# A change to a kernel

A Trainium2 kernel in raw Bass. Each change is traced through the code before it is run; then its result is given, and at the end why.

## The inputs

From the reference program:

~~~python
D_MODEL = 1024
BATCH = 1
SEQ = 256
DEPTH = 2
GRID_W = 64
CTX_LEN = 256
D_MIX = D_MODEL
HEAD_DIM = 64
CONV_CH = D_MIX // 4
CONV_K = 3
ATT_HEADS = D_MIX // 2 // HEAD_DIM
ATT_KV_HEADS = 2
ATT_GROUP = ATT_HEADS // ATT_KV_HEADS
WINDOW = 128
BLOCK = 128
GLA_HEADS = D_MIX // 4 // HEAD_DIM
GLA_DK = HEAD_DIM
GLA_DV = HEAD_DIM
GLA_RANK = 16
GLA_NORMALIZER = 16.0
GLA_CHUNK = 32
D_FF = ((8 * D_MODEL + 3 * 256 - 1) // (3 * 256)) * 256
N_MOD = 6
ROPE_BASE = 10000.0
EPS = 1e-6
COL_SIZES = (CONV_CH, CONV_CH, CONV_CH,
             ATT_HEADS * HEAD_DIM, ATT_KV_HEADS * HEAD_DIM, ATT_KV_HEADS * HEAD_DIM,
             GLA_HEADS * GLA_DK, GLA_HEADS * GLA_DK, GLA_HEADS * GLA_DV, GLA_HEADS * GLA_DV,
             2 * GLA_RANK)
N_IN = sum(COL_SIZES)
COL_SPLITS = tuple(int(v) for v in np.cumsum(COL_SIZES)[:-1])
N_MEM = 256
MLSTM_HEADS = 4
MLSTM_HEAD_DIM = D_MODEL // 16
MLSTM_WIDTH = MLSTM_HEADS * MLSTM_HEAD_DIM
MLSTM_CHUNK = 64
MLSTM_CONV = 4
def setup_inputs(seed=0):
    out = dict(first_inputs(seed))
    for name, value in second_inputs(seed + 1).items():
        if name != "x":
            out[name + "_2"] = value
    return out
def setup_inputs(seed=0):
    import zlib
    import numpy as np
    out = dict(_drawn_inputs(seed))
    spreads = {}
    factors = {'attn_sink': 3.886,
     'gla_norm_g': 3.989,
     'mlstm_b_i_2': 51.435,
     'conf_ln_b_2': 3.094,
     'norm_xattn_w_2': 3.54,
     'norm_final_w_2': 8.481,
     'mlstm_norm_w_2': 3.621}
    for name, (base, spread) in spreads.items():
        noise = np.random.default_rng([zlib.crc32(name.encode()), seed]).standard_normal(out[name].shape)
        drawn = base * np.exp(spread * noise) if base else spread * noise
        out[name] = __import__('jax').numpy.asarray(drawn.astype(out[name].dtype))
    for name, factor in factors.items():
        out[name] = (out[name] * factor).astype(out[name].dtype)
    return out
~~~

## The kernel

This version passes the check below. Parts that the changes do not touch are left out, as marked.

~~~python
from contextlib import ExitStack
import numpy as np
import concourse.bass as bass
from concourse import mybir
F32 = mybir.dt.float32
F32R = mybir.dt.float32r
U8 = mybir.dt.uint8
ALU = mybir.AluOpType
ACT = mybir.ActivationFunctionType
AX = mybir.AxisListType
P = 128
D = 1024
KT = D // P
T = 256
TT = T // P
EPS = 1e-6
DEPTH = 2
FF = 2816
FT = FF // P
# ... lines 20 to 26 left out
MOD_PIECES = 6 * D // 256
# ... lines 28 to 33 left out
    at, n = {}, 0
# ... lines 35 to 43 left out
        at[name, 0] = (n, n + width)
# ... lines 45 to 47 left out
CONST = {}
N_CONST = 0
for _name, _w in (("mean", P), ("pair", 2), ("ident", P), ("head_mean", P), ("tri", P), ("tri_r", P), ("ones", P),
# ... lines 51 to 64 left out
def split_place(s):
    kinds = stream_kinds()
    at = [n for n, kind in enumerate(kinds) if kind == "split"]
    return at[s] if s < len(at) else s - len(at) + len(kinds)
def build(nc, A, y_out):
    with ExitStack() as ctx:
        place = {"at": -(-nc.sbuf_base // 32) * 32}
        def sb(name, shape, dt=F32, over=None):
            n = int(np.prod(shape[1:])) * (1 if dt == U8 else 4)
            at = place[over] if over else place["at"]
            if not over:
                place[name] = at
# ... lines 77 to 87 stand in the diff
        ring = sb("ring", [P, SLOTS, PIECE])
        ring_lo = sb("ring_lo", [P, SLOTS, PIECE], F32R, over="ring")
        ring_hi = sb("ring_hi", [P, SPLITS, PIECE], F32R)
        cst = sb("cst", [P, N_CONST])
        vec = sb("vec", [P, N_VEC])
        lvl_mask = sb("lvl_mask", [P, LEVELS, P], U8)
        gate_w = sb("gate_w", [64, DEPTH, 256])
        modT = sb("modT", [P, DEPTH, 48, 2])
        a1 = sb("a1", [P, DEPTH, 2, KT, 2])
        c_in = sb("c_in", [P, KT * 2])
        c_mat = sb("c_mat", [P, KT, 32])
        rows_a = sb("rows_a", [P, 16, 256], over="a_hi")
        sc = sb("sc", [P, 96])
        overflow = sb("overflow", [P, 1], mybir.dt.int32)
        assert place["at"] <= nc.sbuf_usable_end
        psum = ctx.enter_context(nc.psum_tensor("psum", [P, 8, 512], F32))
        bank = [psum[:, i, :] for i in range(8)]
        Zt = Z[:, :].rearrange("p (f n) -> p f n", n=2 * T)
        hflat = hT[:, :, :].rearrange("p a b -> p (a b)")
        mixflat = mixT[:, :, :].rearrange("p a b -> p (a b)")
        def const(name, lo=0, hi=None):
            a, b = CONST[name]
            return cst[:, a + lo:(b if hi is None else a + hi)]
# ... lines 111 to 114 left out
        def sem(name):
            if name not in sems:
                sems[name] = ctx.enter_context(nc.semaphore(name))
            return sems[name]
        def await_next(e, name, n=1):
            k = seen[e.engine, name] = seen.get((e.engine, name), 0) + n
            e.wait_ge(sem(name), k)
# ... lines 122 to 125 left out
        def link(e, ins):
            name = f"own_{str(e.engine).split('.')[-1]}"
            ins.then_inc(sem(name), 1)
            await_next(e, name)
# ... lines 130 to 136 left out
        stream = {"n": 0, "s": 0, "release": False}
        splits, wanted = {}, {}
        LOOP = 2 * FFN_PIECES
        def piece_slot(pe, it=0):
            n, s = stream["n"], stream["s"]
            stream["n"] += 1
            stream["s"] += 1
            pe.wait_ge(sem("piece_split"), s + 1 + it * LOOP)
            return ring_hi[:, s % SPLITS, :], ring_lo[:, n % SLOTS, :]
# ... lines 146 to 150 left out
        def split_ahead(e, who, more=1, it=0, upto=None):
            wanted[who] = wanted.get(who, AHEAD) + more
            end = wanted[who] if upto is None else min(wanted[who], upto)
            for s in range(splits.get(who, 0), end):
                n = split_place(s)
                raw, hi, lo = ring[:, n % SLOTS, :], ring_hi[:, s % SPLITS, :], ring_lo[:, n % SLOTS, :]
                if who == "act":
# ... lines 158 to 160 left out
                    e.activation(hi, raw, ACT.Copy).then_inc(sem("piece_rounded"), 1)
# ... lines 162 to 165 left out
        def mm(pe, *args, last_of=None, **kw):
            ins = pe.matmul(*args, **kw)
            if last_of:
                ins.then_inc(sem(last_of), 1)
            elif stream["release"]:
                ins.then_inc(sem("piece_used"), 1)
                stream["release"] = False
            return ins
# ... lines 174 to 177 left out
        def pe_products(pe, groups, ready, who=None, late=None, at=range(4), inside=lambda k: None, before=lambda g: None):
# ... lines 179 to 181 left out
            def term(g, k):
# ... lines 183 to 185 left out
                for i, (w, a) in enumerate(((hi, 0), (hi, 1), (lo, 0))):
                    last = k == len(terms) - 1 and i == 2
                    mm(pe, bank[at[g % 4]][:, 0:n], stationary(w, a), moving(w, a), start=k == 0 and i == 0, stop=last,
                       last_of=f"product_in_{whose(g, who)}" if last else None)
# ... lines 190 to 212 left out
        def take_products(e, me, groups, who=None, between=lambda g: None, upto=None, at=range(4)):
            for g, (_, rows_, n, evs, held) in enumerate(groups):
# ... lines 215 to 221 left out
                for ev in evs:
                    if ev[0] == "copy":
                        _, out, scale, a, b = ev
# ... lines 225 to 245 left out
        def h(part, k, a, b):
            return (h_lo if part else a_hi)[:, k, a:b]
        def mix(part, k, a, b):
            return (mix_lo if part else a_hi)[:, k, a:b]
        def copy(out, n, scale=1.0):
            return [("copy", out, scale, 0, n)]
        def feature_major(outs, a, b, scale=1.0, rows_=P):
# ... lines 253 to 258 left out
        def token_major(outs, first=0, lo=0, n=256, held="new"):
# ... lines 260 to 267 left out
        def pe_norm(pe, n0, n1):
            for k in range(KT):
                await_next(pe, "squared")
                mm(pe, bank[0][:, n0:n1], const("mean"), hT[:, k, n0:n1], start=k == 0, stop=k == KT - 1,
                   last_of="mean_square" if k == KT - 1 else None)
        def pe_mean(pe, b, tiles, n0, n1, last_of="mean_square"):
            sq = base(pe, "squared")
            for k in tiles:
# ... lines 276 to 279 left out
                mm(pe, bank[b][:, n0:n1], const("mean"), hT[:, k, n0:n1], start=k == tiles[0], stop=k == tiles[-1],
                   last_of=last_of if k == tiles[-1] else None)
            advance(pe, "squared", KT)
        def act_square(act, k, n0, n1, gains=None):
# ... lines 284 to 312 left out
        def act_rms(act, b, n0, n1):
# ... lines 314 to 316 left out
            act.activation(rs, rs, ACT.Exp, scale=-0.5).then_inc(sem("inverse_rms"), 1)
# ... lines 318 to 353 left out
        def dve_later_half(dve, segment, first):
            def step(g):
                if first <= g < first + KT:
                    dve_norm_tile(dve, [segment], g - first)
                if first < g <= first + KT:
                    dve_rest_tile(dve, [segment], g - first - 1, "late_split")
            return step
        rs_last = hT[:, 0, T:2 * T]
        def pe_last_norm(pe, pre):
            for k in range(KT):
                if k % 2 == 0:
                    pe.wait_ge(sem("last_squared"), 4 * (pre == "o") + k // 2 + 1)
                mm(pe, bank[2][:, 0:T], const("mean"), hT[:, k, 0:T], start=k == 0, stop=k == KT - 1,
                   last_of="last_mean" if k == KT - 1 else None)
        def act_last_norm(act, pre):
            act.preload_act_table_set("natural_log")
            for b in range(4):
                act.wait_ge(sem(pre + "_x_added"), N_EXP * 4 + b + 1)
                act.activation(hT[:, 2 * b:2 * b + 2, 0:T], xT[:, 2 * b:2 * b + 2, 0:T], ACT.Square)\
# ... lines 373 to 375 left out
            act.activation(rs_last, rs_last, ACT.Exp, scale=-0.5).then_inc(sem("last_root"), 1)
        def dve_last_norm(dve, pre):
            dve.wait_ge(sem("last_root"), 1 + (pre == "o"))
            for k in range(KT):
                ins = dve.scalar_tensor_tensor(hT[:, k, 0:T], xT[:, k, 0:T], v("final2", 0, k, k + 1), rs_last,
                                               ALU.mult, ALU.mult)
                if k % 4 == 3:
                    ins.then_inc(sem("y_ready"), 1)
        def act_split_mix(act, tiles, n):
            for k in tiles:
                act.activation(a_hi[:, k, 0:n], mixT[:, k, 0:n], ACT.Copy).then_inc(sem("mix_rounded"), 1)
        def dve_split_mix(dve, tiles, n):
            for k in tiles:
                await_next(dve, "mix_rounded")
# ... lines 390 to 409 stand in the diff
            for k in range(KT):
                await_next(pe, ready)
                for f in range(2):
                    for half in range(2):
# ... lines 414 to 420 stand in the diff
                between(f)
            for q in range(2 * FT):
                half, f = divmod(q, FT)
                if q % 4 == 0:
                    w = piece_slot(pe, )
# ... lines 426 to 435 stand in the diff
            act.preload_act_table_set("silu_and_others")
            for f in range(FT + 1):
                if f < FT:
# ... lines 439 to 450 stand in the diff
                split_ahead(act, "act")
                if j in (FT // 4 + 1, FT // 2 - 1):
                    half = int(j > FT // 4 + 1)
                    for q in range(4 * half, 4 * half + 4):
                        act.wait_ge(sem("down_added"), run * 8 + q + 1)
                        act_square(act, q, off, off + T, gains)
        def dve_ffn(dve, run, off, gains, upto=4, n1=None, between=lambda f: None):
            n1 = off + T if n1 is None else n1
# ... lines 459 to 471 stand in the diff
                if j == FT // 4 + 1:
                    for k in range(1, 4):
                        dve_sum_squares(dve, k, off, n1, k + 1 == upto)
# ... lines 475 to 480 stand in the diff
                    dve.scalar_tensor_tensor(x, ps, gains(q), x, ALU.mult, ALU.add).then_inc(sem("down_added"), 1)
            for k in range(4, upto):
                dve_sum_squares(dve, k, off, n1, k + 1 == upto)
            advance(dve, "squared", KT)
        BUF, TURN, MIX = 3, 2, 3
        def s_buf(pair, i, e):
            b = 2 * (i % BUF) + e
            return hflat[:, b * 514:(b + 1) * 514] if pair["sinks"] else hT[:, b, 0:T]
        def pt_buf(pair, j, e):
            b = 2 * (j % 2) + e
# ... lines 491 to 495 left out
        def pe_attention(pe, pairs, between=lambda i: None):
# ... lines 497 to 499 left out
            for i in range(n + MIX):
                if i < n:
# ... lines 502 to 506 left out
                    for j in range(len(p["scores"][0])):
                        for e in range(2):
                            l, r, m = p["scores"][e][j]
                            last = j == len(p["scores"][0]) - 1
                            mm(pe, bank[(6 if p["apart"] else 0) + e][:, 0:m], l, r, start=j == 0, stop=last,
                               last_of=("decays_in" if p["apart"] else "scores") if last else None)
                    if i >= 1 and p["apart"]:
                        pe.wait_ge(sem("scores_read"), s_rd + 2 * i)
                    for e in range(2 if p["apart"] else 0):
                        l, r = p["apart"][e]
                        mm(pe, bank[e][:, 0:p["nk"]], l, r, start=True, stop=True, last_of="scores")
# ... lines 518 to 546 left out
        def act_attention(act, pairs, between=lambda i: None):
            n = len(pairs)
            nm, td, mx, sk = (base(act, x) for x in ("neg_max", "turned", "mixed", "sink_put"))
            for i in range(n + MIX):
                if i < n:
# ... lines 552 to 555 left out
                    for e in range(2):
                        neg = cols(i, NEG_MAX)[:, e:e + 1]
                        if p["apart"]:
                            s = s_buf(p, i, e)[:, 0:p["nk"]]
                            act.activation(s, s, ACT.Exp, bias=neg).then_inc(sem("exps"), 1)
# ... lines 561 to 670 left out
        lr_ones = Zt[0:64, 17, :]
        def lrT(d):
            return Zt[32 * d:32 * d + 16, 17, :]
        def pe_mod_piece(pe, m):
# ... lines 675 to 677 left out
            for k in range(KT):
                q = slice(k % 4 * 32, k % 4 * 32 + 32)
                mm(pe, bank[6 + m % 2][q, 0:256], c_mat[:, k, :], w[:, k * 256:(k + 1) * 256], start=k < 4, stop=k >= 4,
                   last_of="mod_sums" if k == KT - 1 else None)
            stream["release"] = True
# ... lines 683 to 688 left out
        def act_mod_rows(act, m):
            act.wait_ge(sem("mod_sums"), m + 1)
            act.activation(mod_row(m), bank[6 + m % 2][:, 0:256], ACT.Copy).then_inc(sem("mod_rows"), 1)
        def pe_mod_columns(pe, ms):
            pe.wait_ge(sem("mod_rows"), ms.stop)
            for m in ms:
                for j in range(2):
                    mm(pe, bank[7][:, 256 + 4 * m + 2 * j:258 + 4 * m + 2 * j], mod_row(m)[:, j * P:(j + 1) * P],
                       const("pair"), start=True, stop=True, last_of="mod_columns" if m == ms.stop - 1 and j == 1 else None)
        def dve_mod_take(dve, first, n):
            layer, p = divmod(first, MOD_PIECES)
            link(dve, dve.tensor_tensor(modT[:, layer, 2 * p:2 * (p + n), :],
# ... lines 701 to 707 stand in the diff
                    ins = dve.scalar_tensor_tensor(a1[:, layer, i, :, :], modT[:, layer, lo:lo + 8, :], 1.0,
                                                   v(name, layer).unsqueeze(2).to_broadcast([P, KT, 2]),
                                                   ALU.add, ALU.mult)
                    link(dve, ins)
        IN_HEADS = (range(EARLY, EARLY + 12), range(MOD_PIECES + EARLY, MOD_PIECES + EARLY + 4))
        IN_LEVELS = (range(IN_HEADS[0].stop, MOD_PIECES + EARLY), range(IN_HEADS[1].stop, 2 * MOD_PIECES))
        def pe_first(pe):
# ... lines 715 to 723 left out
        def act_first(act):
            act.wait_ge(sem("c_in"), 16)
            act.wait_ge(sem("c_cleared"), 1)
            act.activation(c_mat[:, :, 0:2], c_in[:, :].rearrange("p (k s) -> p k s", s=2), ACT.Silu)\
# ... lines 728 to 777 left out
        def act_in_steps(act, layer):
            def step(g):
                if g in (GATES_IN + 1, GATES_IN + 2):
                    act_log_sigmoid(act, Z[:, 1024 * (g - GATES_IN - 1):1024 * (g - GATES_IN)])
                if g == TURNS + 1:
                    await_next(act, "values_turned")
                    act.activation(tok[:, :].rearrange("p (t n) -> p t n", t=4)[:, :, 0:P],
                                   bank[7].rearrange("p (t n) -> p t n", t=4), ACT.Copy).then_inc(sem("values_taken"), 1)
# ... lines 786 to 822 left out
        HALVES = (slice(0, HD), slice(HD, P))
        def b1_pairs(layer):
            pairs = []
            for s in range(2 if layer == 0 else 1):
                for t in range(4):
                    for q in range(TT):
# ... lines 829 to 836 left out
                        pairs.append(dict(apart=None, nk=nk, mask=mask, init=sinks, sinks=sinks,
# ... lines 838 to 840 left out
                            place=[(r, slice(0, P)) for r in HALVES], out=mixT[:, 2 + t, at]))
# ... lines 842 to 851 left out
        gO = psum[:, 0:2, :].rearrange("p b (u c n) -> p c (b u) n", u=2, c=2)
# ... lines 853 to 857 left out
        def pe_gla_gates(pe, layer):
            for t in range(4):
                for d in range(2):
                    ps = bank[4 + 2 * d + t // 2][:, (t % 2) * 256:(t % 2 + 1) * 256]
                    at = slice(32 * d, 32 * d + 17)
                    mm(pe, ps, lr_ones[at, t * P:(t + 1) * P], gate_w[at, layer, :], start=True, stop=True,
                       last_of="gates" if t % 2 else None)
# ... lines 865 to 891 left out
        def dve_gla_logs(dve):
            for g, t_abs in gate_halves:
                link(dve, dve.tensor_scalar(g, g, 0.0, 1.0 / 16, ALU.min, ALU.mult))
            for g, t_abs in gate_halves:
                await_next(dve, "log1p")
                dve.scalar_tensor_tensor(g, t_abs, -1.0 / 16, g, ALU.mult, ALU.add).then_inc(sem("log_gates"), 1)
# ... lines 898 to 942 left out
        def act_gla_levels(act, layer):
            n = 2 * T if layer == 0 else T
            for l in range(LEVELS):
                for d in range(2):
                    await_next(act, "level_decay")
                    e = gE[d][:, :, 0:n]
                    act.activation(e, e, ACT.Exp).then_inc(sem("level_exp"), 1)
# ... lines 950 to 955 left out
                if l in (3, 4):
                    d = l - 3
                    act.activation(gQ[:, d, :, 0:n], gB[d][:, :, 0:n], ACT.Exp).then_inc(sem("query_exp"), 1)
# ... lines 959 to 966 left out
        def dve_gla_levels(dve, layer):
# ... lines 968 to 1018 left out
            first, end = batch(layer)
            await_next(dve, "mod_columns", len(IN_LEVELS[layer]) // 2 + 1)
            if layer == 0:
                dve_mod_take(dve, first, MOD_PIECES - first)
                first = MOD_PIECES
# ... lines 1024 to 1028 left out
        def pe_gla_out(pe, layer):
# ... lines 1030 to 1044 left out
            def step(b):
                await_next(pe, "keys_copied")
                for j in (2 * b, 2 * b + 1):
                    t = STEPS[j][1]
                    for c in range(2):
                        mm(pe, kv(j)[:, c * P:(c + 1) * P], gKt[:, j, c * P:(c + 1) * P],
                           tok[:, t * 384 + P + c * P:t * 384 + P + (c + 1) * P], start=True, stop=True,
                           last_of="state_step" if j % 2 and c == 1 else None)
# ... lines 1053 to 1061 left out
            first = base(pe, "state_first")
            own = base(pe, "state")
            uses = [(i, d) for i in range(3) for d in range(2) if ORDER[d][i + 1] in outs]
            for i, d in uses:
                t = ORDER[d][i + 1]
                if i == 0:
                    pe.wait_ge(sem("state_first"), first + d + 1)
                else:
                    pe.wait_ge(sem("state"), own + 2 * (i - 1) + d + 1)
                for c in range(2):
                    for r in range(2):
                        rr = slice(r * HD, (r + 1) * HD)
                        last = (i, d) == uses[-1] and c == 1 and r == 1
# ... lines 1075 to 1078 left out
        def act_gla_out(act, layer):
            split_ahead(act, "act", 0)
            for b in range(3):
                await_next(act, "keys_turned")
                act.activation(gKt[:, 2 * b:2 * b + 2, :].rearrange("p j n -> p (j n)"), bank[4 + b][:, :], ACT.Copy)\
                   .then_inc(sem("keys_copied"), 1)
            for d in range(2):
                await_next(act, "state_step")
                act.activation(gS[:, state(d, 0), :, :].rearrange("p c n -> p (c n)"), kv(2 * d), ACT.Copy)\
                   .then_inc(sem("state_first"), 1)
            advance(act, "state_step", 1)
        def dve_gla_out(dve, layer):
            n = 2 * T if layer == 0 else T
            def step(d, i):
                t = ORDER[d][i]
                j = STEPS.index((d, t))
                for c in range(2):
                    ins = dve.scalar_tensor_tensor(gS[:, state(d, i), c, :], gS[:, state(d, i - 1), c, :],
                                                   gD[:, d, t, c:c + 1], kv(j)[:, c * P:(c + 1) * P], ALU.mult, ALU.add)
                link(dve, ins)
                dve.nop().then_inc(sem("state"), 1)
# ... lines 1100 to 1105 left out
            split_ahead(dve, "dve", 1)
            await_next(dve, "state_step")
            for d in range(2):
                step(d, 2)
            dve_split_mix(dve, range(2, 6), n)
        gSq = hflat[:, 0:1024].rearrange("p (c n) -> p c n", c=2)
        gR = hflat[:, 1024:2048].rearrange("p (c n) -> p c n", c=2)
# ... lines 1113 to 1121 stand in the diff
            n = 2 * T if layer == 0 else T
# ... lines 1123 to 1147 stand in the diff
            res = []
            for d in range(KT):
                c = d % per_piece
                w_ = per_piece * P
                terms = [((lambda w, _, k=k, c=c: w[:, k * w_ + c * P:k * w_ + (c + 1) * P]),
                          (lambda _, p, k=k: mix(p, k, 0, n))) for k in tiles]
                evs = [("resid", xT[:, d, s * T:(s + 1) * T], gains(d, s), s * T, (s + 1) * T) for s in range(n // T)]
                res.append((terms, P, n, evs, "new" if c == 0 else "same"))
            return res
        UP = mixT[:, 0:5, :].rearrange("p a b -> p (a b)")[:, 0:4 * 259].rearrange("p (c n) -> p c n", c=4)
# ... lines 1158 to 1161 left out
        BH = Z[:, 18 * 512:18 * 512 + 1536].rearrange("p (h n) -> p h n", h=4)
# ... lines 1163 to 1174 left out
        def z2(i):
            return Zt[:, i, 0:T]
        def b2_groups(layer):
            g = feature_major([z2(8), z2(9)], 0, T)
            g += feature_major([z2(6), z2(7)], 0, T)
# ... lines 1180 to 1201 left out
        def pe_mixer(pe, layer):
            def step(g):
                if g == CONV:
                    w = whole_slot(pe)
                    pe.wait_ge(sem("shifted"), 256 * (layer + 1))
                    for c in range(2):
                        for m in range(8):
                            for q in range(4):
                                at = ((c * 4 + q) * 8 + m) * 32
                                mm(pe, bank[5][32 * q:32 * q + 32, c * T:(c + 1) * T], w[:, at:at + 32],
                                   CPS[:, c, q, 4 * m:4 * m + T], start=m == 0, stop=m == 7,
                                   last_of="conv_sums" if m == 7 and q == 3 else None)
# ... lines 1214 to 1219 left out
                if g == MEANS:
                    await_next(pe, "conv_out", 2)
                    for c in range(2):
                        mm(pe, bank[6][:, 0:T], const("mean"), z2(6 + c), start=c == 0, stop=c == 1,
                           last_of="ln_mean" if c == 1 else None)
                if g == VARS:
                    for c in range(2):
                        await_next(pe, "ln_squared")
                        mm(pe, bank[7][:, 0:T], const("mean"), z2(8 + c), start=c == 0, stop=c == 1,
                           last_of="ln_var" if c == 1 else None)
            return step
        def act_mixer(act, layer):
            def step(g):
# ... lines 1233 to 1241 left out
                if g == MEANS + 1:
                    for c in range(2):
                        await_next(act, "ln_centred")
                        act.activation(z2(8 + c), z2(6 + c), ACT.Square).then_inc(sem("ln_squared"), 1)
                if g == VARS:
                    await_next(act, "ln_var")
                    link(act, act.activation(rms2(0), bank[7][:, 0:T], ACT.Ln, bias=EPS, scale=4.0))
                    act.activation(rms2(0), rms2(0), ACT.Exp, scale=-0.5).then_inc(sem("ln_rms"), 1)
# ... lines 1250 to 1318 left out
        def dve_decay_columns(dve, j):
# ... lines 1320 to 1322 left out
            both = cst[:, CONST["ones"][0]:CONST["strict"][1]]
# ... lines 1324 to 1332 left out
        def fox_pairs():
            pairs = []
            for c in range(4):
                for q in range(TT):
                    nk, at = (q + 1) * P, slice(q * P, (q + 1) * P)
                    pairs.append(dict(apart=None, nk=nk, mask=causal(q), init=[3 * NEG] * 2, sinks=None,
# ... lines 1339 to 1341 left out
                        place=[(r, slice(0, P)) for r in HALVES], out=mixT[:, 4 + c, at]))
            return pairs
        def mlstm_pairs():
            pairs = []
            for c in range(2):
                for q in range(TT):
                    nk, at = (q + 1) * P, slice(q * P, (q + 1) * P)
                    pairs.append(dict(nk=nk, mask=causal(q), init=[FC[:, q, 2 * c + e:2 * c + e + 1] for e in range(2)],
# ... lines 1350 to 1352 left out
                        place=[(r, slice(0, P)) for r in HALVES], out=Zt[:, 6 + c, at]))
# ... lines 1354 to 1366 left out
        def dve_mix_step(dve, layer):
            def step(i):
                if i in (2, 3):
                    dve_split_mix(dve, (i,), T)
                c = (i - 7) // 2
                if i % 2 == 1 and 0 <= c < 4:
                    dve_split_mix(dve, (4 + c,), T)
# ... lines 1374 to 1401 stand in the diff
            for j in range(2):
                g += feature_major([z2(2 * j), z2(2 * j + 1)], 0, T, float(P) ** -0.5)
            for j in range(2):
                g += feature_major([z2(4 + 2 * j), z2(5 + 2 * j)], T, 2 * T)
            for j in range(2):
                g += token_major([tok[:, t * 768 + 256 * j:t * 768 + 256 * (j + 1)] for t in range(2)], 2)
            return g
        def x_pairs():
            return [dict(apart=None, nk=T, mask=const("masks", 128, 384), init=[3 * NEG] * 2, sinks=None,
                         scores=[[(Zt[:, h, q * P:(q + 1) * P], z2(4 + h), T)] for q in range(TT)],
                         v=[[tok[:, t * 768 + h * P:t * 768 + (h + 1) * P] for t in range(2)]] * 2,
                         place=[(slice(0, P), slice(q * P, (q + 1) * P)) for q in range(TT)],
                         out=mixT[:, h, 0:T]) for h in range(4)]
# ... lines 1415 to 1418 left out
        CMP = mixT[:, 0, 0:128].rearrange("p (t i j) -> p t i j", t=2, i=N_EXP)
        EQ = mixT[:, 1, 0:16].rearrange("p (t e) -> p t e", t=2)
# ... lines 1421 to 1423 left out
        y_e = Z[:, 7680:8704]
        silu_b = [Z[:, 8704 + i * 256:8960 + i * 256] for i in range(2)]
        hid_tok = [Z[:, 9216 + i * 256:9472 + i * 256] for i in range(2)]
        place_w = [Z[:, 9728 + i * 256:9984 + i * 256] for i in range(2)]
        select_w = Z[:, 10240:10496].rearrange("p (t n) -> p t n", t=2)
        select = Zr[:, 10496:11008].rearrange("p (t u n) -> p t u n", t=2, u=2)
        g_part = [a_hi[:, 4 * i:4 * i + 4, :].rearrange("p a b -> p (a b)") for i in range(2)]
        g_sums = [psum[:, 6:8, :].rearrange("p a b -> p (a b)"), psum[:, 0:2, :].rearrange("p a b -> p (a b)")]
        def hid_e(f, part):
            return Zr[:, (2 * f + part) * P:(2 * f + part + 1) * P]
# ... lines 1434 to 1475 left out
        def act_router(act):
            await_next(act, "logits_below_max")
            act.activation(EX[:, :, :], EX[:, :, :], ACT.Exp).then_inc(sem("logits_exp"), 1)
# ... lines 1479 to 1484 left out
        def pe_router(pe):
# ... lines 1486 to 1493 left out
            for b, last in ((1, "tri"), (2, "ones")):
                mm(pe, bank[b][:, 0:N_EXP], const("ones"), RK[:, 0, :], start=True, stop=False)
                mm(pe, bank[b][:, 0:N_EXP], const(last), RK[:, 1, :], start=False, stop=True,
                   last_of="choice_counts" if b == 2 else None)
# ... lines 1498 to 1514 left out
        def pe_gather(pe, pre, r, pair):
            pe.wait_ge(sem(pre + "_selected"), r + 1)
            for k in range(KT if pair else 0):
# ... lines 1518 to 1520 left out
                for t in range(2):
                    mm(pe, g_sums[k // 4][:, k % 4 * T:(k % 4 + 1) * T], g_tok[2 + t][:, k * P:(k + 1) * P],
                       select[:, t, :, :].rearrange("p u n -> p (u n)"), start=False, stop=t == 1,
                       last_of=pre + "_gathered" if k % 4 == 3 and t == 1 else None)
# ... lines 1525 to 1527 left out
        def act_gather(act, pre, r, i, pair):
# ... lines 1529 to 1534 left out
            act.activation(place_w[i], bank[3][:, 0:T], ACT.Copy).then_inc(sem(pre + "_gates_placed"), 1)
# ... lines 1536 to 1598 left out
        def act_expert(act, pre, r, i, it, pair):
# ... lines 1600 to 1615 left out
            for j in range(PAIRS):
                if j:
                    split_ahead(act, "act", it=it)
                if j == PAIRS // 2 + 1:
                    act.wait_ge(sem(pre + "_down"), r * 2 + 1)
                    act.activation(y_e[:, 0:512], bank[4], ACT.Copy).then_inc(sem(pre + "_y_copied"), 1)
                    act_gather(act, pre, r + 1, 1 - i, pair + 1 if i == 1 else None)
            act.wait_ge(sem(pre + "_down"), r * 2 + 2)
            act.activation(y_e[:, 512:1024], bank[5], ACT.Copy).then_inc(sem(pre + "_y_copied"), 1)
# ... lines 1625 to 1666 left out
        def act_experts(act, pre, first):
            n0, w0 = splits["act"], wanted["act"]
            for _ in range(2):
                act.nop().then_inc(sem(pre + "_y_copied"), 1)
# ... lines 1671 to 1703 left out
        def act_two_norms(act):
# ... lines 1705 to 1707 left out
            act.activation(rs_two, rs_two, ACT.Exp, scale=-0.5).then_inc(sem("inverse_rms"), 1)
# ... lines 1709 to 1723 left out
        def act_mem_root(act, f):
            if f == MEM_SQUARES:
                act.wait_ge(sem("mem_in"), 16)
            if MEM_SQUARES <= f < MEM_SQUARES + KT:
                k = f - MEM_SQUARES
                act.activation(hT[:, k, T:2 * T], xT[:, k, T:2 * T], ACT.Square).then_inc(sem("mem_squared"), 1)
            if f == MEM_ROOT:
                act.wait_ge(sem("mem_mean"), 1)
                link(act, act.activation(rs_mem, bank[4][:, 0:T], ACT.Ln, bias=EPS))
                act.activation(rs_mem, rs_mem, ACT.Exp, scale=-0.5).then_inc(sem("mem_root"), 1)
                act.preload_act_table_set("silu_and_others")
        def dve_mem_norm(dve, f):
# ... lines 1736 to 1747 left out
            for k in (2 * k, 2 * k + 1) if 0 <= k < KT // 2 else ():
                dve.tensor_tensor(xT[:, k, T:2 * T], xT[:, k, T:2 * T], rs_mem, ALU.mult).then_inc(sem("mem_normed"), 1)
# ... lines 1750 to 1765 left out
        def _(sp):
# ... lines 1767 to 1771 left out
            for n in range(2 * SLOTS):
                if n == 2:
                    sp.dma_start(xT[:, :, 0:T], A["xT"]).then_inc(sem("x_in"), 16)
                    sp.dma_start(xT[:, :, T:2 * T], A["ctxT"]).then_inc(sem("x_in"), 16)
# ... lines 1776 to 1780 left out
                if n == EARLY:
                    sp.dma_start(cst[:, N_FIRST:N_CONST], A["constants"][:, N_FIRST:N_CONST]).then_inc(sem("rest_in"), 16)
                    sp.dma_start(Z[:, 0:LEVELS * P], A["level_masks"]).then_inc(sem("rest_in"), 16)
# ... lines 1784 to 1801 left out
            for half in range(2):
                sp.wait_ge(sem("y_ready"), half + 1)
                tiles = slice(4 * half, 4 * half + 4)
                sp.dma_start(y_out[:, tiles, :], hT[:, tiles, 0:T]).then_inc(sem("y_stored"), 16)
# ... lines 1806 to 1860 left out
        def _(act):
# ... lines 1862 to 1890 left out
            for layer in range(DEPTH):
# ... lines 1892 to 1918 left out
                else:
# ... lines 1920 to 1928 left out
                    act.nop()
        @block.vector
        def _(dve):
            for layer in range(DEPTH):
                n = 2 * T if layer == 0 else T
                if layer == 0:
                    dve_first(dve)
                await_next(dve, "inverse_rms")
                if layer == 0:
                    dve_apply(dve, [b1_segment(0, 0, 0), b1_segment(0, 0, 1)])
                else:
                    dve_apply(dve, [b1_segment(1, 0, 0)])
# ... lines 1941 to 1947 stand in the diff
                phase_end(dve)
                dve_attention(dve, b1_pairs(layer))
                phase_end(dve)
                dve_gla_levels(dve, layer)
                dve_gla_out(dve, layer)
                dve_gla_norm(dve, layer)
                total = dve_sum_residual(n)
                take_products(dve, "dve", out_groups(range(KT), n, gate_gain(layer, 0), 2), "dve", lambda g: total(dve, g),
# ... lines 1956 to 2007 left out
        def _(pool):
            for layer in range(DEPTH):
                pool_sinks(pool, b1_pairs(layer), layer * B1_PHASES // DEPTH + 1)
            pool.dma_start(xT[:, :, T:2 * T], A["memT"]).then_inc(sem("mem_in"), 16)
# ... lines 2012 to 2039 left out
    after = np.where(r[None, :] >= r[:, None], 0.0, NEG)
# ... lines 2041 to 2148 left out
        stream=np.concatenate(pieces, 0), xT=turned(i["x"][0]), ctxT=turned(i["ctx"][0]), memT=turned(i["mem_2"][0]),
# ... lines 2150 to 2159 left out
~~~

## The check

Each version is built for the chip and then run in the instruction-level simulator with its race detector on. The run must end, and the outputs must be finite and agree with the reference within bounds. A version can fail by a data race, a semaphore race, a deadlock, NaN or inf, wrong values, a read of memory that it has not written, or a refusal by the build. The simulator fills memory that was never written with NaN and refuses most reads of bytes that still belong to an earlier tile. The race detector takes semaphore waits and drains, with what follows from them, as order. Queue order serves between TensorE's matmuls and transposes, except in the row-tile case below; on another engine it does not order a compute instruction's write after an earlier compute instruction's read, whatever the distance. It also counts as data races, when nothing orders them, two engines on one PSUM bank and 32-partition quadrant, reads included; two matmuls from different row tiles of one tiling mode into one bank and quadrant; and two Pool instructions in which different Q7 cores both read or both write the same 16 partitions, the cores being counted from each operand's start partition. A wait on an engine's compute instruction covers its earlier compute instructions. Most reads of SBUF or PSUM bytes last written under another tensor's name are refused, padding included.

## Change 1, to the kernel above

~~~diff
--- before.py
+++ after.py
@@ -77,11 +77,12 @@
                 place["at"] += -(-n // 32) * 32
             return nc.alloc_sbuf_tensor_at(name, shape, dt, offset=at)
         xT = sb("xT", [P, KT, 2 * T])
-        hT = sb("hT", [P, KT, 2 * T])
-        h_lo = sb("h_lo", [P, KT, 2 * T], F32R, over="hT")
         mixT = sb("mixT", [P, KT, 2 * T])
         mix_lo = sb("mix_lo", [P, KT, 2 * T], F32R, over="mixT")
         a_hi = sb("a_hi", [P, KT, 2 * T], F32R)
+        hT = sb("hT", [P, KT, 2 * T])
+        h_lo = sb("h_lo", [P, KT, 2 * T], F32R, over="hT")
+        h_parts = sb("h_parts", [P, 2, KT, 2 * T], F32R, over="a_hi")
         Z = sb("Z", [P, FT * 2 * T])
         Zr = sb("Zr", [P, FT * 2 * T], F32R, over="Z")
         tok = sb("tok", [P, 4 * 384])
@@ -390,20 +391,30 @@
                 dve.tensor_tensor(mix_lo[:, k, 0:n], mixT[:, k, 0:n], a_hi[:, k, 0:n].bitcast(F32),
                                   ALU.subtract).then_inc(sem("mix_split"), 1)
         THREE = ((0, 0), (0, 1), (1, 0))
+        def hid_parts(f):
+            return Zr[:, f * 2 * T:(f + 1) * 2 * T]
         def hid(f, part, of=None):
             at = f * 2 * T + part * T
             return (Zr if of is None else of)[:, at:at + T]
         def ups(run):
             return bank[4:8] if run == 1 else bank[0:4]
+        def up_parts(run, f):
+            first = (4 if run == 1 else 0) + 2 * (f % 2)
+            x = psum[:, first:first + 2, :].rearrange("p b (u n) -> p b u n", u=2)
+            return x[:, :, 0, :], x[:, :, 1, :]
+        def up_sums(f):
+            return mixT[:, 2 + f % 2, :].rearrange("p (b n) -> p b n", b=2)
+        def up_rests(f):
+            return mixT[:, 4 + f % 2, :].rearrange("p (b n) -> p b n", b=2)
+        APART = FT - 2
         def downs(run, half):
             return bank[0:4] if (run == 1) != (half == 1) else bank[4:8]
         def pe_ffn(pe, run, off=0, ready="h_split", between=lambda f: None):
             def up(w, f, half, k):
-                for i, (wp, ap) in enumerate(THREE):
-                    last = k == KT - 1 and i == 2
-                    mm(pe, ups(run)[2 * (f % 2) + half][:, 0:T], w[wp][:, k * 256 + half * P:k * 256 + (half + 1) * P],
-                       h(ap, k, off, off + T), start=k == 0 and i == 0, stop=last,
-                       last_of="up" if last and half else None)
+                out, at, last = ups(run)[2 * (f % 2) + half], slice(k * 256 + half * P, k * 256 + (half + 1) * P), k == KT - 1
+                mm(pe, out, w[0][:, at], h_parts[:, :, k, off:off + T], start=k == 0, stop=last)
+                mm(pe, out[:, 0:T], w[1][:, at], h(0, k, off, off + T), start=False, stop=last,
+                   last_of="up" if last and half else None)
                 if k == KT - 1 and half:
                     stream["release"] = True
             w = [piece_slot(pe), piece_slot(pe)]
@@ -414,7 +425,7 @@
                         up(w[f], f, half, k)
             for f in range(2, FT):
                 w = piece_slot(pe)
-                pe.wait_ge(sem("hidden_full"), run * FT + f - 1)
+                pe.wait_ge(sem("up_summed"), run * FT + f - 1)
                 for half in range(2):
                     for k in range(KT):
                         up(w, f, half, k)
@@ -426,10 +437,16 @@
                 if half == 0:
                     pe.wait_ge(sem("hidden"), run * FT + f + 1)
                 for d in range(4):
+                    out, at = downs(run, half)[d], slice((q % 4) * 512 + d * P, (q % 4) * 512 + (d + 1) * P)
+                    if f < APART:
+                        mm(pe, out, w[0][:, at], hid_parts(f), start=f == 0, stop=f == APART - 1,
+                           last_of="down_rest" if f == APART - 1 else None)
+                        mm(pe, out[:, 0:T], w[1][:, at], hid(f, 0), start=False, stop=False)
+                        continue
                     for i, (wp, ap) in enumerate(THREE):
                         last = f == FT - 1 and i == 2
-                        mm(pe, downs(run, half)[d][:, 0:T], w[wp][:, (q % 4) * 512 + d * P:(q % 4) * 512 + (d + 1) * P],
-                           hid(f, ap), start=f == 0 and i == 0, stop=last, last_of="down" if last else None)
+                        mm(pe, out[:, 0:T], w[wp][:, at], hid(f, ap), start=False, stop=last,
+                           last_of="down" if last else None)
                 if q % 4 == 3:
                     stream["release"] = True
         def act_ffn(act, run, off, gains=None, between=lambda f: None):
@@ -439,12 +456,14 @@
                     split_ahead(act, "act")
                     act.wait_ge(sem("up"), run * FT + f + 1)
                     if f >= 2:
-                        act.wait_ge(sem("hidden_full"), run * FT + f - 1)
-                    act.activation(mixT[:, f % 2, 0:T], ups(run)[2 * (f % 2)][:, 0:T], ACT.Silu)\
-                       .then_inc(sem("silu"), 1)
+                        act.wait_ge(sem("up_summed"), run * FT + f - 1)
+                    act.activation(up_rests(f), up_parts(run, f)[1], ACT.Copy).then_inc(sem("up_rest"), 1)
                 if f >= 1:
                     act.wait_ge(sem("hidden_full"), run * FT + f)
                     act.activation(hid(f - 1, 0), hid(f - 1, 1, Z), ACT.Copy).then_inc(sem("hidden_rounded"), 1)
+                if f < FT:
+                    act.wait_ge(sem("up_summed"), run * FT + f + 1)
+                    act.activation(mixT[:, f % 2, 0:T], up_sums(f)[:, 0, :], ACT.Silu).then_inc(sem("silu"), 1)
                 between(f)
             act.preload_act_table_set("natural_log")
             for j in range(FT // 2):
@@ -459,13 +478,16 @@
             for f in range(FT + 1):
                 if f < FT:
                     split_ahead(dve, "dve")
-                    dve.wait_ge(sem("silu"), run * FT + f + 1)
-                    dve.tensor_tensor(hid(f, 1, Z), mixT[:, f % 2, 0:T], ups(run)[2 * (f % 2) + 1][:, 0:T], ALU.mult)\
-                       .then_inc(sem("hidden_full"), 1)
+                    dve.wait_ge(sem("up_rest"), run * FT + f + 1)
+                    dve.tensor_tensor(up_sums(f), up_parts(run, f)[0], up_rests(f), ALU.add)                       .then_inc(sem("up_summed"), 1)
                 if f >= 1:
                     dve.wait_ge(sem("hidden_rounded"), run * FT + f)
                     dve.tensor_tensor(hid(f - 1, 1), hid(f - 1, 1, Z), hid(f - 1, 0).bitcast(F32), ALU.subtract)\
                        .then_inc(sem("hidden"), 1)
+                if f < FT:
+                    dve.wait_ge(sem("silu"), run * FT + f + 1)
+                    dve.tensor_tensor(hid(f, 1, Z), mixT[:, f % 2, 0:T], up_sums(f)[:, 1, :], ALU.mult)\
+                       .then_inc(sem("hidden_full"), 1)
                 between(f)
             for j in range(FT // 2):
                 split_ahead(dve, "dve")
@@ -475,6 +497,11 @@
                 if j not in (FT // 4, FT // 2 - 1):
                     continue
                 half = int(j > FT // 4)
+                for q in range(4 * half, 4 * half + 4):
+                    dve.wait_ge(sem("down_rest"), run * 8 + q + 1)
+                    rest, x = downs(run, half)[q % 4][:, T:2 * T], xT[:, q, off:off + T]
+                    ins = dve.scalar_tensor_tensor(x, rest, gains(q), x, ALU.mult, ALU.add)
+                link(dve, ins)
                 for q in range(4 * half, 4 * half + 4):
                     dve.wait_ge(sem("down"), run * 8 + q + 1)
                     ps, x = downs(run, half)[q % 4][:, 0:T], xT[:, q, off:off + T]
@@ -701,7 +728,6 @@
                                         bank[7][:, 256 + 4 * first:256 + 4 * (first + n)].rearrange("p (j s) -> p j s", s=2),
                                         v("b_mod", layer, 2 * p, 2 * (p + n)).unsqueeze(2).to_broadcast([P, 2 * n, 2]),
                                         ALU.add))
-            dve.nop().then_inc(sem("mod_taken"), 1)
             for i, name in ((0, "norm1"), (1, "norm2")):
                 lo = 8 + 24 * i
                 if 2 * p <= lo < 2 * (p + n):
@@ -1113,9 +1139,9 @@
         def pe_head_means(pe, layer):
             n = 2 * T if layer == 0 else T
             for c in range(2):
-                await_next(pe, "gla_squared")
+                await_next(pe, "head_squared")
                 mm(pe, bank[5 + c][:, 0:n], const("head_mean"), gSq[:, c, 0:n], start=True, stop=True,
-                   last_of="gla_mean_square")
+                   last_of="head_mean_square")
         def by_tile(x, n):
             return x[:, 0:n].rearrange("p (t n) -> p t n", n=P)
         def act_gla_norm(act, layer):
@@ -1123,25 +1149,25 @@
             act.preload_act_table_set("natural_log")
             await_next(act, "gla_sum")
             for c in range(2):
-                act.activation(by_tile(gSq[:, c, :], n), gO[:, c, 0:n // P, :], ACT.Square).then_inc(sem("gla_squared"), 1)
+                act.activation(by_tile(gSq[:, c, :], n), gO[:, c, 0:n // P, :], ACT.Square).then_inc(sem("head_squared"), 1)
             for c in range(2):
-                await_next(act, "gla_mean_square")
+                await_next(act, "head_mean_square")
                 ins = act.activation(gR[:, c, 0:n], bank[5 + c][:, 0:n], ACT.Ln, bias=EPS)
             link(act, ins)
             for c in range(2):
-                act.activation(gR[:, c, 0:n], gR[:, c, 0:n], ACT.Exp, scale=-0.5).then_inc(sem("gla_rms"), 1)
+                act.activation(gR[:, c, 0:n], gR[:, c, 0:n], ACT.Exp, scale=-0.5).then_inc(sem("head_rms"), 1)
             for c in range(2):
-                await_next(act, "gla_normed")
+                await_next(act, "head_normed")
                 act_split_mix(act, (6 + c,), n)
         def dve_gla_norm(dve, layer):
             n = 2 * T if layer == 0 else T
             for c in range(2):
-                await_next(dve, "gla_rms")
+                await_next(dve, "head_rms")
                 link(dve, dve.scalar_tensor_tensor(by_tile(gR[:, c, :], n), by_tile(gR[:, c, :], n), v("gla_g", layer),
                                                    gO[:, c, 0:n // P, :], ALU.mult, ALU.mult))
                 dve.tensor_tensor(mixT[:, 6 + c, 0:n], gR[:, c, 0:n], Zt[:, 15 + c, 0:n], ALU.mult)\
-                   .then_inc(sem("gla_normed"), 1)
-            await_next(dve, "gla_normed", 2)
+                   .then_inc(sem("head_normed"), 1)
+            await_next(dve, "head_normed", 2)
             dve_split_mix(dve, (6, 7), n)
         OUT_BANKS = (2, 3, 4, 7)
         def out_groups(tiles, n, gains, per_piece):
@@ -1374,28 +1400,28 @@
             return step
         def act_m_square(act, layer, c):
             act.wait_ge(sem("heads_out"), heads_before[layer] + 10 + 2 * c)
-            act.activation(z2(8 + c), z2(6 + c), ACT.Square).then_inc(sem("m_squared"), 1)
+            act.activation(z2(8 + c), z2(6 + c), ACT.Square).then_inc(sem("head_squared"), 1)
         def pe_m_means(pe):
             for c in range(2):
-                await_next(pe, "m_squared")
-                mm(pe, bank[2 + c][:, 0:T], const("head_mean"), z2(8 + c), start=True, stop=True, last_of="m_mean_square")
+                await_next(pe, "head_squared")
+                mm(pe, bank[2 + c][:, 0:T], const("head_mean"), z2(8 + c), start=True, stop=True, last_of="head_mean_square")
         def act_m_norm(act, layer):
             act_m_square(act, layer, 1)
             act.preload_act_table_set("natural_log")
-            await_next(act, "m_mean_square", 2)
+            await_next(act, "head_mean_square", 2)
             both = Zt[:, 12:14, T:2 * T]
             link(act, act.activation(both, psum[:, 2:4, 0:T], ACT.Ln, bias=EPS))
-            act.activation(both, both, ACT.Exp, scale=-0.5).then_inc(sem("m_rms"), 1)
+            act.activation(both, both, ACT.Exp, scale=-0.5).then_inc(sem("head_rms"), 1)
             for c in range(2):
-                await_next(act, "m_normed")
+                await_next(act, "head_normed")
                 act_split_mix(act, (c,), T)
         def dve_m_norm(dve, layer):
-            await_next(dve, "m_rms")
+            await_next(dve, "head_rms")
             for c in range(2):
                 link(dve, dve.scalar_tensor_tensor(z2(6 + c), z2(6 + c), v("m_norm", layer, c, c + 1), rms2(c),
                                                    ALU.mult, ALU.mult))
-                dve.tensor_tensor(mixT[:, c, 0:T], z2(6 + c), z2(4 + c), ALU.mult).then_inc(sem("m_normed"), 1)
-            await_next(dve, "m_normed", 2)
+                dve.tensor_tensor(mixT[:, c, 0:T], z2(6 + c), z2(4 + c), ALU.mult).then_inc(sem("head_normed"), 1)
+            await_next(dve, "head_normed", 2)
             dve_split_mix(dve, (0, 1), T)
         def x_groups(layer):
             g = []
@@ -1941,7 +1967,7 @@
                 if layer == 0:
                     dve.wait_ge(sem("rest_in"), 48)
                     link(dve, dve.tensor_copy(lvl_mask[:, :, :].rearrange("p l n -> p (l n)"), Z[:, 0:LEVELS * P]))
-                dve.memset(lr_ones, 1.0).then_inc(sem("masks_taken"), 1)
+                dve.memset(lr_ones, 1.0)
                 later = dve_later_half(dve, b1_segment(1, 0, 1), 0) if layer else lambda g: None
                 steps = dve_in_steps(dve, layer)
                 take_products(dve, "dve", b1_groups(layer), B1_WHO, lambda g: (later(g), steps(g)), FIRST_SPLITS[layer])
~~~

### Trace

1. Hunks in order.
- a. `hT`/`h_lo` move behind `a_hi`; new name `h_parts` [P,2,KT,512] F32R laid over `a_hi` and `hT`.
- b. New views `hid_parts`, `up_parts`, `up_sums` (`mixT` tiles 2,3), `up_rests` (tiles 4,5), `APART` = 20. `up` becomes two matmuls, the first 512 wide reading `h_parts`.
- c. PE waits on `up_summed` in place of `hidden_full`.
- d. Down loop: for f < 20 two matmuls, new `down_rest`; for f = 20, 21 three with `start=False`.
- e. ACT: copy of the second half-columns to `up_rests` (`up_rest`); Silu reads `up_sums`; the f ≥ 2 wait becomes `up_summed`.
- f. DVE: add into `up_sums` (`up_summed`); multiply moved later.
- g. DVE reads columns T:2T of the down banks after `down_rest`.
- h. `mod_taken` nop removed.
- i–k. `gla_*` and `m_*` semaphores merged into four `head_*` names.
- l. `masks_taken` increment removed.

2. Layout. Each of `a_hi` and `hT` takes 8·512·4 = 16384 B, a multiple of 32, so `h_parts[:, 0]` covers `a_hi` and `h_parts[:, 1]` covers `hT`. With `over` set, `place["at"]` does not advance; no SBUF growth. `h_parts[:, :, k, off:off+T]` has a step of 4096 elements, 2×256 = 512 columns, one bank.

3. Who writes under the name `h_parts`? The name occurs twice: its allocation and `mm(pe, out, w[0][:, at], h_parts[:, :, k, off:off + T], ...)`. No hunk touches the writers of the normalised activations, so none writes under it. The printed writers use other names: `act.activation(a_hi[:, k, 0:n], mixT[:, k, 0:n], ACT.Copy)`, `act.activation(hT[:, k, T:2 * T], ...)`; the old read went through `h(part, ...)`, that is `a_hi` and `h_lo`. The check refuses most reads of bytes last written under another tensor's name.

4. Does an alias escape that rule, given that the kernel has several? Split writes go to the alias that is later read: `dve.tensor_tensor(mix_lo[...], mixT[...], ...)` then `mix(1, ...)`; `hid(f - 1, 1)` under `Zr` reads `hid(f - 1, 1, Z)`, written under `Z`; `ring_lo` is written by the split and read by PE. `pe_norm` reads `hT` after squares are written to it (writer lines left out). Each printed case reads under the name of the last write. `h_parts` has no such write, so the first `up(w[0], 0, 0, 0)` of run 0 reads bytes belonging to `a_hi` and `h_lo`. This holds on every schedule, and comes as the first new instruction of the FFN.

5. Up accumulation. f=0, half 0, k=0: the 512-wide matmul has `start=True`, then the 256-wide one adds onto columns 0:256. At k=7 the wide matmul carries `stop=True` and the narrow one follows with `start=False, stop=True`. The Trainium skill, PSUM — Partial Sum Buffer, states that `last_mm` has no observable effect and the bits stay set, so the narrow one accumulates. Columns 0:256 hold hi·hi + lo·hi, columns 256:512 hi·lo; their sum equals the old three terms. Each of banks `2*(f%2)+half` holds one group.

6. Up banks, run 0. f=0 uses banks 0,1. ACT waits `up` ≥ 1, reads both, increments `up_rest`; DVE waits `up_rest` ≥ 1 before reading the same banks, so the two readers are in turn. PE at f=2 waits `up_summed` ≥ 1, which follows both reads. f=11 waits 10 (add of f=9); f=21 waits 20 (add of f=19). The DVE add takes one PSUM input only.

7. `up_rests(f)` reuse: ACT at f=2 waits `up_summed` ≥ 1, the add that read tile 4. Closed by that wait.

8. `up_sums(2)` overwrites tile 2, read by Silu(0) on ACT and by multiply(0) on DVE. DVE waits `up_rest` ≥ 3. ACT's copy(2) follows Silu(0), Silu(1) and, in trip f=1, `act.wait_ge(sem("hidden_full"), run * FT + f)` = 1, which is multiply(0). The wait on copy(2) covers earlier ACT instructions, so both reads are ordered.

9. Silu(2) overwrites `mixT[:, 0, 0:T]`, read by multiply(0). The removed `hidden_full` wait guarded this; in trip f=2 ACT waits `hidden_full` ≥ 2 before the Silu, which is stronger.

10. Deadlock? ACT trip 1: copy(1) needs `up` ≥ 2; round(0) needs `hidden_full` ≥ 1, given by DVE trip 0 after Silu(0); Silu(1) needs `up_summed` ≥ 2, the first step of DVE trip 1, needing only copy(1). Trip 22 does round(21) and subtract(21) alone. No cycle in the printed lines; `split_ahead` bodies are partly left out.

11. Down banks, run 0 half 0: banks 4–7. f=19, d=0: the wide matmul into bank 4 increments `down_rest` to 1; the next instruction `mm(pe, out[:, 0:T], w[1][:, at], hid(f, 0), ...)` writes bank 4 again, and f=20, 21 write it six more times. DVE, at j=5, waits only `down_rest` ≥ 1 and reads `downs(run, half)[0][:, T:2 * T]` on all 128 partitions. Is anything ordering that read against those writes? PE's waits there are `hidden` and `piece_split`: f=20 is q=20, a new `piece_slot`, but the narrow matmul of f=19 and f=21 pass no wait on the DVE read. The same skill page states that two engines on one bank and quadrant collide even at disjoint columns. This is a data race, for each d and half, though later than step 4.

12. `hid_parts(f)` reads `Zr` columns written by `hid(f, 0)` and `hid(f, 1)`, both under `Zr`, behind `hidden` ≥ f+1. Name and order hold. `link(dve, ins)` orders the rest updates of `xT` before the second update.

13. Merged semaphores. `await_next` counts per engine and name. `head_squared`: 2 increments and 2 PE waits per use in both mixers. `head_mean_square`: 2 and 2. `head_rms`: 2 per GLA use, 1 per mLSTM use, matched by DVE. `head_normed`: 2 increments, ACT and DVE each count 2. One engine increments each, so the running totals agree. The call of `act_m_square` for c=0 is left out.

14. `mod_taken` and `masks_taken`: no printed line waits on either, and any waiter would lie in lines left out. What orders the `lr_ones` memset before `pe_gla_gates` is likewise not printed; the two `phase_end(dve)` calls lie between.

15. Weighing. Two faults stand. The read under `h_parts` (steps 3–4) is certain and is met at the first up matmul of the first FFN. The bank conflict at `down_rest` (step 11) lies some 20 down trips later in the same FFN. No operand was found that a printed rule bars at build. The forecast is a refused read of bytes last written under another tensor's name.

Verdict before the run: it reads memory that it has not written, or goes out of bounds (chance of passing: 4 in 100).

### Result

The version read memory that it had not written, or went out of bounds.

~~~text
RuntimeError: Attempt to read data for sbuf tensor h_parts_55 (id: 12) accessed memory that's potentially conflicting with
  - a_hi_52 (line 78, 
~~~

## Trying a fix

Steps 3 and 4: the message names `h_parts_55` and, before it is cut, `a_hi_52` from line 78. One tensor must own both halves, and its views serve all writers. Step 11's down-bank race is mended too: the rest read needs `down`, after the bank's last matmul.

~~~diff
--- before.py
+++ after.py
@@ -80,8 +80,10 @@
         mixT = sb("mixT", [P, KT, 2 * T])
         mix_lo = sb("mix_lo", [P, KT, 2 * T], F32R, over="mixT")
-        a_hi = sb("a_hi", [P, KT, 2 * T], F32R)
-        hT = sb("hT", [P, KT, 2 * T])
-        h_lo = sb("h_lo", [P, KT, 2 * T], F32R, over="hT")
-        h_parts = sb("h_parts", [P, 2, KT, 2 * T], F32R, over="a_hi")
+        h_parts = sb("h_parts", [P, 2, KT, 2 * T], F32R)
+        place["a_hi"] = place["h_parts"]
+        place["hT"] = place["h_parts"] + KT * 2 * T * 4
+        hT = sb("hT", [P, KT, 2 * T], over="hT")
+        a_hi = h_parts[:, 0, :, :]
+        h_lo = h_parts[:, 1, :, :]
         Z = sb("Z", [P, FT * 2 * T])
         Zr = sb("Zr", [P, FT * 2 * T], F32R, over="Z")
@@ -440,6 +442,5 @@
                     out, at = downs(run, half)[d], slice((q % 4) * 512 + d * P, (q % 4) * 512 + (d + 1) * P)
                     if f < APART:
-                        mm(pe, out, w[0][:, at], hid_parts(f), start=f == 0, stop=f == APART - 1,
-                           last_of="down_rest" if f == APART - 1 else None)
+                        mm(pe, out, w[0][:, at], hid_parts(f), start=f == 0, stop=f == APART - 1)
                         mm(pe, out[:, 0:T], w[1][:, at], hid(f, 0), start=False, stop=False)
                         continue
@@ -499,5 +500,5 @@
                 half = int(j > FT // 4)
                 for q in range(4 * half, 4 * half + 4):
-                    dve.wait_ge(sem("down_rest"), run * 8 + q + 1)
+                    dve.wait_ge(sem("down"), run * 8 + q + 1)
                     rest, x = downs(run, half)[q % 4][:, T:2 * T], xT[:, q, off:off + T]
                     ins = dve.scalar_tensor_tensor(x, rest, gains(q), x, ALU.mult, ALU.add)
~~~

Writes through `a_hi` and `h_lo` now carry the name that the wide matmul reads, at the same addresses and with the same 32768 bytes. Waiting for `down` puts both reads of a bank after its last write, with unchanged counts of 8 per run. Risks are left-out lines that need `a_hi` as a tensor rather than a view, other users of the wider banks or `mixT` tiles, and waits on the removed increments. Passing is somewhat more likely than not. Chance of passing: 66 in 100.

The patched version stopped with an error in the simulator.

~~~text
RuntimeError: I-2151: start=False matmul into psum outside an open accumulation group in that PSUM bank (none started, already stopped, or the data belongs to another group): missing start=True?
~~~

### A second try, on top of the first

The reported name conflict is gone, and a fault that it hid now shows: I-2151, a `start=False` matmul outside an open group. In `up`, at k = 7, the wide matmul carries `stop=last`, then the narrow one follows into the same bank with `start=False`. The down loop repeats the slip: `stop=f == APART - 1` closes the bank at f = 19, before a narrow matmul and the terms of f = 20 and 21. Step 5 argued from the chip's bits, but the check also tracks the group. The change brought in both stops. This repair puts the only stop on the bank's last matmul. Here that one is also 512 columns wide; since the rest read already waits for `down`, f = 20 and 21 can take the paired form too.

~~~diff
--- before.py
+++ after.py
@@ -409,5 +409,4 @@
         def up_rests(f):
             return mixT[:, 4 + f % 2, :].rearrange("p (b n) -> p b n", b=2)
-        APART = FT - 2
         def downs(run, half):
             return bank[0:4] if (run == 1) != (half == 1) else bank[4:8]
@@ -415,7 +414,8 @@
             def up(w, f, half, k):
                 out, at, last = ups(run)[2 * (f % 2) + half], slice(k * 256 + half * P, k * 256 + (half + 1) * P), k == KT - 1
-                mm(pe, out, w[0][:, at], h_parts[:, :, k, off:off + T], start=k == 0, stop=last)
-                mm(pe, out[:, 0:T], w[1][:, at], h(0, k, off, off + T), start=False, stop=last,
-                   last_of="up" if last and half else None)
+                for wide in ((False, True) if last else (True, False)):
+                    mm(pe, out if wide else out[:, 0:T], w[int(not wide)][:, at],
+                       h_parts[:, :, k, off:off + T] if wide else h(0, k, off, off + T),
+                       start=k == 0 and wide, stop=last and wide, last_of="up" if last and half and wide else None)
                 if k == KT - 1 and half:
                     stream["release"] = True
@@ -441,12 +441,8 @@
                 for d in range(4):
                     out, at = downs(run, half)[d], slice((q % 4) * 512 + d * P, (q % 4) * 512 + (d + 1) * P)
-                    if f < APART:
-                        mm(pe, out, w[0][:, at], hid_parts(f), start=f == 0, stop=f == APART - 1)
-                        mm(pe, out[:, 0:T], w[1][:, at], hid(f, 0), start=False, stop=False)
-                        continue
-                    for i, (wp, ap) in enumerate(THREE):
-                        last = f == FT - 1 and i == 2
-                        mm(pe, out[:, 0:T], w[wp][:, at], hid(f, ap), start=False, stop=last,
-                           last_of="down" if last else None)
+                    last = f == FT - 1
+                    for wide in ((False, True) if last else (True, False)):
+                        mm(pe, out if wide else out[:, 0:T], w[int(not wide)][:, at], hid_parts(f) if wide else hid(f, 0),
+                           start=f == 0 and wide, stop=last and wide, last_of="down" if last and wide else None)
                 if q % 4 == 3:
                     stream["release"] = True
~~~

Each bank now has one start, on its first wide matmul, and one stop, on its last wide matmul, with nothing after it. The increments of `up` and `down` keep their counts of one per f and one per bank and half, and the three products are all summed once. The remaining risks are a left-out user of `mixT` tiles 2 to 5 or of the upper bank columns, and the removed increments; these weigh less than what is closed. Chance of passing: 72 in 100.

The patched version passed the check.

The run confirms naming, group order and the remaining waits together, not on a chip; no hunk was tested alone, nor was the race at `down_rest` reported. The second message named no line, but on TensorE the stop in `up` comes before the one in the down loop, so the stop in `up` was met. The patch cures the refused read and that race, and closes each group on its last matmul. The new naming alters no address, and the stop flag has no observable effect on the chip; of these mends only the wait for `down` removes a fault that a chip could meet. It gives up `APART` and the early read of the rest columns, so adding the rests of a half no longer overlaps its f = 20, nor f = 21 in the same bank. The wide products stay.

## Why change 1 failed

The deciding rule is the check's: most reads of bytes last written under another tensor's name are refused, and this matmul's is one of them. Before the change, `h(ap, ...)` read each half as `a_hi` or `h_lo`, the names its writers used. The addresses were right and `await_next(pe, ready)` already preceded the first reads, so only the checker objects to the name.

The second rule is the simulator's: a `start=False` matmul, as called in `pe_ffn`, needs an open group in its bank. The kernel before the change kept it, with its one stop on the last of the three terms. Step 5's chip argument stands beside it: the stop flag has no observable effect there.

The race at `down_rest` never ran. The Trainium skill, PSUM — Partial Sum Buffer, says that two engines on one bank and quadrant collide even at disjoint columns.

The trace in hindsight. Steps 3 and 4 decided the first result; the writers of the normalised activations and of `ring_lo` were left out and inferred.

Step 5 is right about the sums on a chip, but passed over the closed group, so step 15's "Two faults stand" is one short. The down loop of step 1d held the same slip.

Step 10 is false once: "the first step of DVE trip 1", where `split_ahead(dve, "dve")` comes first. Step 11's "waits only `down_rest` ≥ 1" passes over `split_ahead` at j=5, whose waits are left out; its banks 4–7, f=19 and six later writes recount correctly, though no run showed the race. Step 14 guessed that `phase_end` lies before `pe_gla_gates`; that call is not printed, and `GATES_IN` in `act_in_steps` suggests that the gates come before both `phase_end` calls.

The first run stopped before testing steps 5 to 12. The patched version keeps the waits of steps 6 to 9 and passes, and so do the merged semaphores and the removed increments of steps 13 and 14.

To carry over. When a change lays a new, wider tensor over existing ones so that one instruction reads them together, find who last wrote those bytes and under which name; this checker refuses most such reads unless the last writes went through that same tensor or slices of it. When it also splits an accumulation into wide and narrow matmuls, put the stop on the last matmul of the group in that bank.
